# A change to a kernel

A Trainium2 kernel in raw Bass. Each change is traced through the code before it is run; then its result is given, and at the end why.

## The inputs

From the reference program:

~~~python
D_MODEL = 1024
BATCH = 1
SEQ = 256
DEPTH = 2
CHUNK = 64
Q_BLOCK = 128
N_A_LAYERS = DEPTH // 2
N_B_LAYERS = DEPTH - N_A_LAYERS
CONV_WIDTH = 31
D_FF = 4 * D_MODEL
N_HEADS = 8
QK_NOPE_DIM = 128
QK_ROPE_DIM = 64
QK_HEAD_DIM = QK_NOPE_DIM + QK_ROPE_DIM
V_HEAD_DIM = 128
Q_LORA_RANK = 384
KV_LORA_RANK = 256
ROPE_BASE = 10000.0
RMS_EPS = 1e-6
LN_EPS = 1e-5
HEAD_DIM = 64
ROPE_DIM = HEAD_DIM // 4
ROPE_THETA = 500000.0
N_FOX_HEADS = 8
N_DSA_HEADS = 8
N_MOBA_HEADS = D_MODEL // HEAD_DIM
DSA_KV_RANK = 128
DSA_NOPE_DIM = HEAD_DIM - ROPE_DIM
DSA_V_DIM = HEAD_DIM
N_IDX_HEADS = 4
IDX_DIM = 64
DSA_TOPK_MAX = 256
MOBA_BLOCK = 256
MOBA_TOPB_MAX = 3
D_FF_2 = 2816
CONV_WIDTH_2 = 3
MOBA_Q_CHUNK = 16
EPS = 1e-6
N_EVEN = (DEPTH + 1) // 2
N_ODD = DEPTH // 2
FOX_WIDTH = N_FOX_HEADS * HEAD_DIM
DSA_WIDTH = N_DSA_HEADS * HEAD_DIM
EVEN_IN_DIM = sum(EVEN_SIZES)
ODD_IN_DIM = 3 * N_MOBA_HEADS * HEAD_DIM
_drawn_inputs = setup_inputs
def setup_inputs(seed=0):
    out = dict(first_inputs(seed))
    for name, value in second_inputs(seed + 1).items():
        if name != "x":
            out[name + "_2"] = value
    return out
def setup_inputs(seed=0):
    import zlib
    import numpy as np
    out = dict(_drawn_inputs(seed))
    spreads = {}
    factors = {'conv_b_pw1': 2.865,
     'conv_ln_b': 2.749,
     'mla_q_norm_g': 3.315,
     'attn_norm_2': 8.0,
     'ffn_norm_2': 8.0,
     'final_norm_2': 2.91,
     'b_fox_f_2': 5.232,
     'g_ckv_2': 8.0,
     'w_uk_2': 2.951,
     'conv_b_2': 8.0}
    for name, (base, spread) in spreads.items():
        noise = np.random.default_rng([zlib.crc32(name.encode()), seed]).standard_normal(out[name].shape)
        drawn = base * np.exp(spread * noise) if base else spread * noise
        out[name] = __import__('jax').numpy.asarray(drawn.astype(out[name].dtype))
    for name, factor in factors.items():
        out[name] = (out[name] * factor).astype(out[name].dtype)
    return out
~~~

## The kernel

This version passes the check below. Parts that the changes do not touch are left out, as marked.

~~~python
from contextlib import ExitStack
import numpy as np
import concourse.bass as bass
from concourse import mybir
P = 128
D = 1024
T = 256
DC = D // P
TT = T // P
D_FF = 4096
FC = D_FF // P
D_FF2 = 2816
GC = D_FF2 // P
TAPS = 31
TAPS2 = 3
HEADS = 8
# ... lines 17 to 19 left out
HD = 64
ROPE2 = 16
IDX_HEADS = 4
# ... lines 23 to 26 left out
SW = 256.0
SX = 4.0
SF = 1.0
INV = 1.0 / (SW * SX)
INVF = 1.0 / (SW * SF)
# ... lines 32 to 34 left out
TAKEN = -3e38
RING = 4
# ... lines 37 to 43 left out
STREAM = [("pw1", 4), ("pw2", 2), ("ff1_0", 8), ("ff2_0", 8), ("kv", 1), ("dq", 1), ("ukv", 1), ("uq", 2),
          ("wo", 2), ("ff1_1", 8), ("ff2_1", 8), ("even", 6), ("oute", 2), ("up_0", 11), ("down_0", 8),
          ("odd", 6), ("outo", 2), ("up_1", 11), ("down_1", 8)]
FIRST = {}
UNITS = 0
for _name, _n in STREAM:
# ... lines 50 to 60 left out
for _name, _n in VECTORS:
# ... lines 62 to 66 left out
CCOLS = 0
for _name, _n in CONSTANTS:
    CCOL[_name] = CCOLS
    CCOLS += _n
NORMS = [("mix_pre_0", DC), ("mix_post_0", DC), ("ffn_pre_0", DC), ("ffn_post_0", DC), ("mix_pre_1", DC),
         ("kv_norm", KV_RANK // P), ("q_norm", Q_RANK // P), ("mix_post_1", DC), ("ffn_pre_1", DC),
         ("ffn_post_1", DC), ("attn_0", DC), ("g_ckv", 1), ("ffn2_0", DC), ("attn_1", DC), ("ffn2_1", DC),
# ... lines 74 to 83 stand in the diff
        found[name] = at
        at += NORM_CHUNKS.get(name, DC)
# ... lines 86 to 91 stand in the diff
    c = np.zeros((P, CCOLS), np.float32)
# ... lines 93 to 123 left out
def conformer_mla_fox_dsa_moba_kernel(nc, w_stream, vec_dram, const_dram, x_dram, pos_dram, out_dram):
    with ExitStack() as ctx:
        def sb(name, shape, dt=F32):
            return ctx.enter_context(nc.sbuf_tensor(name, shape, dt))
        def sem(name):
            return ctx.enter_context(nc.semaphore(name))
# ... lines 130 to 133 left out
        cst = sb("cst", [P, CCOLS])
        h = sb("h", [P, DC, T])
        m = sb("m", [P, DC, T])
        sq = sb("sq", [P, DC, T])
        xn = sb("xn", [P, DC, T])
        x_hi = sb("x_hi", [P, DC, T], F16)
        x_lo = sb("x_lo", [P, DC, T], F16)
        f_hi = sb("f_hi", [P, FC, T], F16)
        f_lo = sb("f_lo", [P, FC, T], F16)
# ... lines 143 to 149 stand in the diff
        sin2 = sb("sin2", [P, T])
        posi = sb("posi", [P, T], I32)
# ... lines 152 to 162 left out
        u_pad = f_hi[:].rearrange("p c t -> p (c t)").bitcast(F32)[:, 0:DC * (TAPS - 1 + T)].rearrange(
            "p (c t) -> p c t", c=DC)
        conv = xn
        ps = ctx.enter_context(nc.psum_tensor("ps", [P, 8, 512], F32))
        STAT = ps[:, 7, 0:T]
        def v(name, i=0, n=1):
            return vec[:, VCOL[name] + i:VCOL[name] + i + n]
        def k(name, n=None):
            n = n or dict(CONSTANTS)[name]
            return cst[:, CCOL[name]:CCOL[name] + n]
        loaded = sem("loaded")
        landed = [sem("landed_0"), sem("landed_1")]
# ... lines 175 to 180 stand in the diff
        scaled = sem("scaled")
        x_hi_ready = sem("x_hi_ready")
        x_lo_ready = sem("x_lo_ready")
        act_step = sem("act_step")
        dve_step = sem("dve_step")
        h_ready = {n: sem(f"h_ready_{n}") for n in ("mix_0", "ffn_0", "mix_1", "ffn_1", "oute", "down_0",
                                                   "outo", "down_1")}
        product = {n: sem(f"{n}_product") for n, _ in STREAM}
        drained = {n: sem(f"{n}_drained") for n, _ in STREAM if n not in h_ready}
        u_product = [sem(f"u_{i}_product") for i in range(2)]
        u_drained = [sem(f"u_{i}_drained") for i in range(2)]
# ... lines 192 to 196 left out
        glu = sem("glu")
        conv_ready = sem("conv_ready")
# ... lines 199 to 207 left out
        f_lo_ready = [sem(f"f_lo_ready_{i}") for i in range(2)]
# ... lines 209 to 212 left out
        p_hi_ready = [sem(f"p_hi_ready_{i}") for i in range(2)]
        p_lo_ready = [sem(f"p_lo_ready_{i}") for i in range(2)]
        swapped = sem("swapped")
        turned = sem("turned")
        tables = sem("tables")
        sines = sem("sines")
# ... lines 219 to 278 left out
        ROPE_AT = {"mla": 0, "even": 5, "odd": 13}
# ... lines 280 to 294 stand in the diff
                    load(i * 2 + 2 + s, s)
            for u in range(UNITS // 2 * 2, UNITS):
                sp.wait_ge(lo_split, 2 * (u - 2) + 2)
                load(u, u % 2)
            for c in range(DC):
                sp.wait_ge(out_written, c + 1)
                sp.dma_start(out_dram[:, c, :], xn[:, c, :]).then_inc(stored, 16)
            sp.wait_ge(stored, 16 * DC)
        @block.tensor
        def _(pe):
            def weights(s, o, n):
                return w_hi[:, s, o:o + n], w_lo[:, s, o:o + n]
            def features(out, s, o, kc, xh, xl, fresh=None):
                for c in range(kc):
                    if fresh:
                        fresh(c)
                    wh, wl = weights(s, o + P * c, P)
                    pe.matmul(out, wh, xh[:, c, :], start=(c == 0), stop=False)
                    pe.matmul(out, wh, xl[:, c, :], start=False, stop=False)
                    last = pe.matmul(out, wl, xh[:, c, :], start=False, stop=(c == kc - 1))
                return last
# ... lines 316 to 329 left out
            def normed(name):
                def fresh(c):
# ... lines 332 to 345 stand in the diff
                n = 0
# ... lines 347 to 362 left out
            def attention(kind):
# ... lines 364 to 366 left out
                for i in range(H + 3 + latent):
# ... lines 368 to 406 left out
                    if latent and 0 <= hd < H:
# ... lines 408 to 410 left out
                            pe.wait_ge(s["o_lo"], c - 1)
# ... lines 412 to 423 stand in the diff
                last = pe.matmul(STAT, k("ones"), sq[:, c, :], start=(c == 0), stop=(c == DC - 1))
            last.then_inc(ln_var, 1)
            linear("pw2", 4, DC, x_hi, x_lo, normed("layer_norm"))
            sums("mix_post_0")
# ... lines 428 to 434 stand in the diff
                    for s in range(2):
                        for j in range(4):
                            if j % 2 == 0:
# ... lines 438 to 453 stand in the diff
            linear("kv", 3, DC, f_hi, f_lo, normed("mix_pre_1"))
            pe.wait_ge(drained["kv"], 3)
            linear("dq", 3, DC, x_hi, x_lo, lambda c: pe.wait_ge(q_in_lo, c + 1))
# ... lines 457 to 551 left out
            linear("oute", 4, DC, x_hi, x_lo, fresh_o)
# ... lines 553 to 559 stand in the diff
                def unit(i, s):
                    for j in range(2):
                        pe.wait_ge(lo_split, i * 4 + (2 * (u0 + s) + j + 1))
# ... lines 563 to 569 stand in the diff
                with pe.Fori(0, units // 2) as i:
# ... lines 571 to 584 stand in the diff
            fresh = normed("attn_1")
# ... lines 586 to 605 left out
        def _(act):
            steps = [0]
            def chain(ins):
                steps[0] += 1
                ins.then_inc(act_step, 1)
                act.wait_ge(act_step, steps[0])
            def hi(g, s, at):
                o = HALF * (g % 2)
                act.wait_ge(landed[s], at)
                act.activation(w_hi[:, s, o:o + HALF], staged[:, s, o:o + HALF], ACT.Copy, scale=SW).then_inc(hi_split, 1)
            def split(g):
                if g < HALVES:
                    hi(g, g // 2 % 2, 16 * (g // 4 + 1))
            def squares(name, src, ready):
                for c in range(NORM_CHUNKS[name]):
# ... lines 621 to 627 stand in the diff
                base = SCALE_AT[name]
# ... lines 629 to 642 left out
            def attention(kind):
# ... lines 644 to 646 left out
                for i in range(H + 3 + latent):
# ... lines 648 to 671 left out
                    if 0 <= hd < H:
                        c, whole = out_of(kind, hd)
                        if whole:
                            act.wait_ge(o_up if latent else s["out"], hd + 1)
# ... lines 676 to 690 stand in the diff
                if j >= 2:
                    act.wait_ge(glu, j - 1)
                act.activation(m[:, 2 * (j % 2), :], ps[:, 2 * j % RING, 0:T], ACT.Sigmoid, bias=v("b_pw1", DC + j),
                               scale=INV).then_inc(drained["pw1"], 1)
                act.wait_ge(product["pw1"], 2 * j + 2)
# ... lines 696 to 701 stand in the diff
            act.wait_ge(ln_inverted, 1)
            act.activation(stat[:, 2, :], stat[:, 1, :], ACT.Sqrt).then_inc(ln_rooted, 1)
            for c in range(DC):
                act.wait_ge(ln_scaled, c + 1)
# ... lines 706 to 718 stand in the diff
                        act.wait_ge(product[one], i * 8 + (n + 1))
# ... lines 720 to 728 left out
                with act.Fori(0, dict(STREAM)[two] // 2) as i:
                    for s in range(2):
                        act.wait_ge(product[two], i * 2 + (s + 1))
# ... lines 732 to 738 stand in the diff
            root("mix_pre_1")
# ... lines 740 to 770 left out
            for n in range(12):
                evac("uq", n, qT[:, n, :])
                if n in (4, 9, 11):
                    split(2 * u0 + 4 + (4, 9, 11).index(n))
# ... lines 775 to 781 stand in the diff
            root("attn_0")
# ... lines 783 to 815 left out
            act.activation(ckvt[:].rearrange("p t r -> p (t r)"), ps[:, 2, 0:T], ACT.Copy).then_inc(ckv_rows, 1)
# ... lines 817 to 846 stand in the diff
                        act.wait_ge(product[down], i * 2 + (s + 1))
                        for e in range(2):
                            g = 2 * (u0 + s) + e + 4
                            if splits:
# ... lines 851 to 858 stand in the diff
            for n in range(16):
# ... lines 860 to 862 left out
            for n in range(16, 20):
                half, t = (n - 16) // 2, n % 2
                evac("odd", n, val[:, t, 512 * half:512 * half + 512], cols=512)
                if t:
                    split(2 * u0 + 8 + 2 * half + 4)
# ... lines 868 to 876 stand in the diff
            def step(ins):
                steps[0] += 1
                ins.then_inc(dve_step, 1)
                return steps[0]
            def chain(ins):
                dve.wait_ge(dve_step, step(ins))
            def lo(s, e, at):
                o = HALF * e
                dve.wait_ge(hi_split, at)
                dve.scalar_tensor_tensor(w_lo[:, s, o:o + HALF], staged[:, s, o:o + HALF], SW, w_hi[:, s, o:o + HALF],
                                         ALU.mult, ALU.subtract).then_inc(lo_split, 1)
            def split(g):
# ... lines 889 to 895 stand in the diff
            def x_lows(name, c, dst):
                dve.wait_ge(x_hi_ready, SPLIT_AT[name] + c + 1)
                dve.scalar_tensor_tensor(dst[1][:, c, :], xn[:, c, :], SX, dst[0][:, c, :], ALU.mult,
# ... lines 899 to 905 stand in the diff
                                                 ALU.mult).then_inc(scaled, 1)
# ... lines 907 to 913 stand in the diff
                        done.append(step(dve.scalar_tensor_tensor(m[:, c, :], m[:, c, :], v(name, c), stat[:, 2, :],
                                                                  ALU.mult, ALU.mult)))
                    if c:
                        dve.wait_ge(dve_step, done[c - 1])
                        dve.tensor_tensor(h[:, c - 1, :], h[:, c - 1, :], m[:, c - 1, :], ALU.add).then_inc(
                            h_ready[ready], 1)
# ... lines 920 to 927 stand in the diff
                        dve.tensor_scalar(m[:, n, :], ps[:, n % RING, 0:T], INV, v("b_pw2", n), ALU.mult,
# ... lines 929 to 942 stand in the diff
                c_tab, s_tab = (k("cos"), k("sin")) if name == "mla" else (cos2[:], sin2[:])
# ... lines 944 to 950 left out
            def attention(kind):
# ... lines 952 to 954 left out
                for i in range(H + 3 + latent):
# ... lines 956 to 978 left out
                    if 0 <= hd < H:
                        c, whole = out_of(kind, hd)
                        if whole:
                            n = c - spec["chunk0"]
                            b = n % 2 if latent else (7, 3)[n % 2]
# ... lines 984 to 1029 stand in the diff
            dve.wait_ge(ln_var, 1)
            chain(dve.tensor_scalar(stat[:, 0, :], STAT, 1.0 / D, LN_EPS, ALU.mult, ALU.add))
# ... lines 1032 to 1034 left out
            for c in range(DC + 1):
                if c < DC:
# ... lines 1037 to 1049 stand in the diff
                    for n in range(8):
# ... lines 1051 to 1058 left out
                        if n % 2 == 1:
# ... lines 1060 to 1070 stand in the diff
                invert(f"ffn_post_{layer}")
# ... lines 1072 to 1077 left out
                    dve.scalar_tensor_tensor(m[:, c, :], h[:, c, :], v("mix_pre_1", c), stat[:, 2, :], ALU.mult,
                                             ALU.mult).then_inc(q_in, 1)
# ... lines 1080 to 1099 left out
            for g in range(2 * FIRST["ukv"] + 4, 2 * FIRST["uq"] + 8):
# ... lines 1101 to 1107 stand in the diff
            invert("attn_0")
            scale("attn_0", h, "attn_0", (x_hi, x_lo))
            for g in range(2 * FIRST["even"] + 4, 2 * FIRST["oute"] + 4):
# ... lines 1111 to 1117 stand in the diff
            bias = v("b_fox", 0, HEADS)
# ... lines 1119 to 1153 left out
            for n in range(TOPK // 8):
# ... lines 1155 to 1162 left out
                dve.wait_ge(dve_step, last)
            chain(dve.tensor_scalar(sel[:], idx[:, TOPK // 8 % 2, :], TAKEN / 2, MASKED, ALU.is_gt, ALU.mult))
# ... lines 1165 to 1181 stand in the diff
                        dve.tensor_scalar(y, pad[:, j, 0:T], taps[0], b, ALU.mult, ALU.add).then_inc(g_tap[layer], 1)
                        dve.wait_ge(g_tap[layer], i * 8 + (2 * n + 1))
                        dve.scalar_tensor_tensor(y, pad[:, j, 1:1 + T], taps[1], y, ALU.mult, ALU.add).then_inc(
                            g_tap[layer], 1)
# ... lines 1186 to 1221 stand in the diff
            for g in range(2 * FIRST["odd"] + 4, 2 * FIRST["outo"] + 4):
# ... lines 1223 to 1232 stand in the diff
def columns(w):
# ... lines 1234 to 1244 left out
    def fill(name, chunks, per_unit, first=0):
# ... lines 1246 to 1254 left out
    for layer in range(2):
# ... lines 1256 to 1279 left out
    for layer in range(2):
# ... lines 1281 to 1294 left out
    for layer in range(2):
# ... lines 1296 to 1312 left out
def kernel(**inputs):
# ... lines 1314 to 1324 left out
    args = [nc.dram_tensor(n, x.shape, mybir.dt.from_np(x.dtype), kind="ExternalInput").ap() for n, x in arrays.items()]
    args.append(nc.dram_tensor("out", (P, DC, T), F32, kind="ExternalOutput").ap())
# ... lines 1327 to 1329 left out
~~~

## The check

Each version is built for the chip and then run in the instruction-level simulator with its race detector on. The run must end, and the outputs must be finite and agree with the reference within bounds. A version can fail by a data race, a semaphore race, a deadlock, NaN or inf, wrong values, a read of memory that it has not written, or a refusal by the build. The simulator fills memory that was never written with NaN and refuses most reads of bytes that still belong to an earlier tile.

## Change 1, to the kernel above

~~~diff
--- before.py
+++ after.py
@@ -74,10 +74,8 @@
          ("final", DC)]
 NORM_AT = {}
 NORM_CHUNKS = dict(NORMS)
-_at = 0
 for _i, (_name, _n) in enumerate(NORMS):
-    NORM_AT[_name] = (_i, _at)
-    _at += _n
+    NORM_AT[_name] = _i
 def _starts(names):
     at, found = 0, {}
     for name in names:
@@ -86,6 +84,10 @@
     return found
 SCALE_AT = _starts(["mix_pre_0", "ffn_pre_0", "mix_pre_1", "kv_norm", "q_norm", "ffn_pre_1", "attn_0", "g_ckv",
                     "ffn2_0", "attn_1", "ffn2_1"])
+SQUARE_AT = _starts(["mix_pre_0", "ffn_pre_0", "mix_pre_1", "kv_norm", "q_norm", "ffn_pre_1", "attn_0", "g_ckv"])
+ADDED_AT = _starts(["mix_post_0", "ffn_post_0", "mix_post_1", "ffn_post_1", "ffn2_0", "attn_1", "ffn2_1", "final"])
+CONV_VECTOR = (0, 2, 4, 6, 7)
+CONV_POOL = (1, 3, 5)
 SPLIT_AT = _starts(["mix_pre_0", "layer_norm", "ffn_pre_0", "mix_pre_1", "kv_norm", "q_norm", "ffn_pre_1", "attn_0",
                     "ffn2_0", "attn_1", "ffn2_1"])
 def constants():
@@ -143,7 +145,7 @@
         qT = sb("qT", [P, 12, T])
         kT = sb("kT", [P, 9, T])
         val = f_lo[:, FC // 2:, :].rearrange("p c t -> p (c t)").bitcast(F32).rearrange("p (t d) -> p t d", t=TT)
-        stat = sb("stat", [P, 3, T])
+        stat = sb("stat", [P, 4, T])
         tmp = sb("tmp", [P, 4, T])
         pad = sb("pad", [P, 2, TAPS2 - 1 + T])
         cos2 = sb("cos2", [P, T])
@@ -175,6 +177,13 @@
         hi_split = sem("hi_split")
         lo_split = sem("lo_split")
         squared = sem("squared")
+        m_squared = sem("m_squared")
+        m_added = sem("m_added")
+        x_loaded = sem("x_loaded")
+        pos_loaded = sem("pos_loaded")
+        conv_product = sem("conv_product")
+        conv_added = sem("conv_added")
+        conv_started = sem("conv_started")
         summed = sem("summed")
         inverted = sem("inverted")
         rooted = sem("rooted")
@@ -280,15 +289,15 @@
         block = ctx.enter_context(nc.Block())
         @block.sync
         def _(sp):
-            sp.dma_start(h[:], x_dram).then_inc(loaded, 16)
+            sp.dma_start(h[:], x_dram).then_inc(x_loaded, 16)
+            sp.dma_start(cst[:], const_dram).then_inc(loaded, 16)
             sp.dma_start(vec[:], vec_dram).then_inc(loaded, 16)
-            sp.dma_start(cst[:], const_dram).then_inc(loaded, 16)
-            sp.dma_start(posi[:], pos_dram).then_inc(loaded, 16)
             def load(u, s):
                 sp.dma_start(staged[:, s:s + 1, :], w_stream[bass.ds(u, 1)].rearrange("u p n -> p u n")).then_inc(
                     landed[s], 16)
             load(0, 0)
             load(1, 1)
+            sp.dma_start(posi[:], pos_dram).then_inc(pos_loaded, 16)
             with sp.Fori(0, UNITS // 2 - 1) as i:
                 for s in range(2):
                     sp.wait_ge(lo_split, i * 4 + 2 * s + 2)
@@ -332,14 +341,23 @@
                     pe.wait_ge(x_lo_ready, SPLIT_AT[name] + c + 1)
                 return fresh
             def sums(name):
-                i, base = NORM_AT[name]
+                i = NORM_AT[name]
                 n = NORM_CHUNKS[name]
                 if i:
                     pe.wait_ge(inverted, i)
+                if name in ADDED_AT:
+                    pe.wait_ge(m_added, ADDED_AT[name] + n)
+                    pe.matmul(STAT, k("ones"), stat[:, 3, :], start=True, stop=True).then_inc(summed, 1)
+                    return
                 for c in range(n):
-                    pe.wait_ge(squared, base + c + 1)
+                    pe.wait_ge(squared, SQUARE_AT[name] + c + 1)
                     last = pe.matmul(STAT, k("ones"), sq[:, c, :], start=(c == 0), stop=(c == n - 1))
                 last.then_inc(summed, 1)
+            def hidden(ready, n):
+                def fresh(c):
+                    if c % 8 == 0 or c == n - 2:
+                        pe.wait_ge(ready, n if c == n - 2 else min(c + 8, n - 2))
+                return fresh
             def linear(name, per_unit, kc, xh, xl, fresh, chunks=None):
                 u0 = FIRST[name]
                 units = dict(STREAM)[name]
@@ -412,12 +430,17 @@
                         r = 64 * (hd % 2)
                         pe.matmul(ps[r:r + 64, c % 2, 0:T], v("w_uv2", HD * hd, HD), tmp[:, hd % 2, :], start=True,
                                   stop=True).then_inc(o_up, 1)
-            pe.wait_ge(loaded, 64)
+            pe.wait_ge(loaded, 32)
             sums("mix_pre_0")
             linear("pw1", 4, DC, x_hi, x_lo, normed("mix_pre_0"))
-            for c in range(DC):
-                pe.wait_ge(conv_ready, c + 1)
-                last = pe.matmul(STAT, k("ones"), conv[:, c, :], start=(c == 0), stop=(c == DC - 1))
+            pe.wait_ge(inverted, 1)
+            order = CONV_VECTOR[:4] + CONV_POOL + CONV_VECTOR[4:]
+            for n, c in enumerate(order):
+                if c in CONV_VECTOR:
+                    pe.wait_ge(conv_ready, CONV_VECTOR.index(c) + 1)
+                else:
+                    pe.wait_ge(conv_added, (CONV_POOL.index(c) + 1) * (TAPS - 1))
+                last = pe.matmul(STAT, k("ones"), conv[:, c, :], start=(n == 0), stop=(n == DC - 1))
             last.then_inc(ln_mean, 1)
             for c in range(DC):
                 pe.wait_ge(ln_squared, c + 1)
@@ -428,7 +451,6 @@
             def mlp(layer):
                 sums(f"ffn_pre_{layer}")
                 one, two = f"ff1_{layer}", f"ff2_{layer}"
-                pe.wait_ge(x_lo_ready, SPLIT_AT[f"ffn_pre_{layer}"] + DC)
                 pe.sem_inc(drained[one], RING)
                 u0 = FIRST[one]
                 with pe.Fori(0, dict(STREAM)[one] // 2) as i:
@@ -438,16 +460,16 @@
                                 pe.wait_ge(lo_split, i * 4 + (2 * (u0 + s) + j // 2 + 1))
                             n = 4 * s + j
                             pe.wait_ge(drained[one], i * 8 + (n + 1))
-                            features(ps[:, n % RING, 0:T], (u0 + s) % 2, j * DC * P, DC, x_hi, x_lo).then_inc(
-                                product[one], 1)
-                pe.wait_ge(f_lo_ready[layer], FC)
+                            features(ps[:, n % RING, 0:T], (u0 + s) % 2, j * DC * P, DC, x_hi, x_lo,
+                                     None if n else normed(f"ffn_pre_{layer}")).then_inc(product[one], 1)
                 pe.sem_inc(drained[two], 2)
                 u0 = FIRST[two]
                 with pe.Fori(0, dict(STREAM)[two] // 2) as i:
                     for s in range(2):
                         pe.wait_ge(lo_split, i * 4 + (2 * (u0 + s) + 2))
                         pe.wait_ge(drained[two], i * 2 + (s + 1))
-                        features(ps[:, s, 0:T], (u0 + s) % 2, 0, FC, f_hi, f_lo).then_inc(product[two], 1)
+                        features(ps[:, s, 0:T], (u0 + s) % 2, 0, FC, f_hi, f_lo,
+                                 None if s else hidden(f_lo_ready[layer], FC)).then_inc(product[two], 1)
                 sums(f"ffn_post_{layer}")
             mlp(0)
             sums("mix_pre_1")
@@ -553,7 +575,6 @@
             def glu_mlp(layer):
                 sums(f"ffn2_{layer}")
                 up, down = f"up_{layer}", f"down_{layer}"
-                pe.wait_ge(x_lo_ready, SPLIT_AT[f"ffn2_{layer}"] + DC)
                 pe.sem_inc(drained[up], 2)
                 pe.sem_inc(u_drained[layer], 2)
                 u0, units = FIRST[up], dict(STREAM)[up]
@@ -563,7 +584,8 @@
                         n = 2 * s + j
                         sl = (u0 + s) % 2
                         pe.wait_ge(drained[up], i * 4 + (n + 1))
-                        features(ps[:, j, 0:T], sl, 2 * j * DC * P, DC, x_hi, x_lo).then_inc(product[up], 1)
+                        features(ps[:, j, 0:T], sl, 2 * j * DC * P, DC, x_hi, x_lo,
+                                 None if n else normed(f"ffn2_{layer}")).then_inc(product[up], 1)
                         pe.wait_ge(u_drained[layer], i * 4 + (n + 1))
                         features(ps[:, 2 + j, 0:T], sl, (2 * j + 1) * DC * P, DC, x_hi, x_lo).then_inc(
                             u_product[layer], 1)
@@ -571,14 +593,14 @@
                     unit(i, 0)
                     unit(i, 1)
                 unit(units // 2, 0)
-                pe.wait_ge(p_lo_ready[layer], GC)
                 pe.sem_inc(drained[down], 2)
                 u0 = FIRST[down]
                 with pe.Fori(0, dict(STREAM)[down] // 2) as i:
                     for s in range(2):
                         pe.wait_ge(lo_split, i * 4 + (2 * (u0 + s) + 2))
                         pe.wait_ge(drained[down], i * 2 + (s + 1))
-                        features(ps[:, s, 0:T], (u0 + s) % 2, 0, GC, f_hi, f_lo).then_inc(product[down], 1)
+                        features(ps[:, s, 0:T], (u0 + s) % 2, 0, GC, f_hi, f_lo,
+                                 None if s else hidden(p_lo_ready[layer], GC)).then_inc(product[down], 1)
             glu_mlp(0)
             sums("attn_1")
             u0 = FIRST["odd"]
@@ -621,7 +643,7 @@
                     ready(c)
                     act.activation(sq[:, c, :], src[:, c, :], ACT.Square).then_inc(squared, 1)
             def root(name):
-                i = NORM_AT[name][0]
+                i = NORM_AT[name]
                 act.wait_ge(inverted, i + 1)
                 act.activation(stat[:, 2, :], stat[:, 1, :], ACT.Sqrt).then_inc(rooted, 1)
             def his(name, dst):
@@ -676,15 +698,30 @@
                             n = c - spec["chunk0"]
                             b = n % 2 if latent else (7, 3)[n % 2]
                             act.activation(x_hi[:, c, :], ps[:, b, 0:T], ACT.Copy, scale=SX).then_inc(s["o_hi"], 1)
-            for g in range(4):
-                split(g)
-            act.wait_ge(loaded, 64)
-            act.wait_ge(tables, 1)
-            act.activation(tmp[:, 2, :], tmp[:, 0, :], ACT.Sin).then_inc(sines, 1)
-            act.activation(tmp[:, 3, :], tmp[:, 0, :], ACT.Sin, scale=0.5).then_inc(sines, 1)
+            act.wait_ge(x_loaded, 16)
             squares("mix_pre_0", h, lambda c: None)
             root("mix_pre_0")
+            split(0)
             his("mix_pre_0", x_hi)
+            for g in range(1, 4):
+                split(g)
+            act.wait_ge(loaded, 32)
+            todo = [(c, tap) for c in CONV_POOL for tap in range(TAPS)]
+            def taps(count, chunks):
+                for _ in range(count):
+                    if not todo or todo[0][0] >= chunks:
+                        return
+                    c, tap = todo.pop(0)
+                    if tap == 0:
+                        act.wait_ge(glu, c + 1)
+                        act.activation(conv[:, c, :], u_pad[:, c, 0:T], ACT.Identity, bias=v("b_dw", c),
+                                       scale=v("taps", c)).then_inc(conv_started, 1)
+                        continue
+                    n = CONV_POOL.index(c) * (TAPS - 1) + tap - 1
+                    if n >= 4:
+                        act.wait_ge(conv_added, n - 3)
+                    act.activation(tmp[:, n % 4, :], u_pad[:, c, tap:tap + T], ACT.Copy,
+                                   scale=v("taps", DC * tap + c)).then_inc(conv_product, 1)
             u0 = FIRST["pw1"]
             for j in range(DC):
                 act.wait_ge(product["pw1"], 2 * j + 1)
@@ -696,6 +733,9 @@
                 act.activation(m[:, 2 * (j % 2) + 1, :], ps[:, (2 * j + 1) % RING, 0:T], ACT.Identity,
                                bias=v("b_pw1", j), scale=INV).then_inc(drained["pw1"], 1)
                 split(2 * u0 + j + 4)
+                if j:
+                    taps(4, j)
+            taps(TAPS * len(CONV_POOL), DC)
             for c in range(DC):
                 act.wait_ge(ln_centred, c + 1)
                 act.activation(sq[:, c, :], conv[:, c, :], ACT.Square).then_inc(ln_squared, 1)
@@ -706,13 +746,16 @@
                 chain(act.activation(xn[:, c, :], xn[:, c, :], ACT.Silu, bias=v("ln_b", c), scale=v("ln_g", c)))
                 act.activation(x_hi[:, c, :], xn[:, c, :], ACT.Copy, scale=SX).then_inc(x_hi_ready, 1)
             behind("pw2", 4)
-            squares("mix_post_0", m, lambda c: act.wait_ge(drained["pw2"], c + 1))
             root("mix_post_0")
             def mlp(layer):
                 one, two = f"ff1_{layer}", f"ff2_{layer}"
                 squares(f"ffn_pre_{layer}", h, lambda c: act.wait_ge(h_ready[f"mix_{layer}"], c + 1))
                 root(f"ffn_pre_{layer}")
                 his(f"ffn_pre_{layer}", x_hi)
+                if layer == 0:
+                    act.wait_ge(tables, 1)
+                    act.activation(tmp[:, 2, :], tmp[:, 0, :], ACT.Sin).then_inc(sines, 1)
+                    act.activation(tmp[:, 3, :], tmp[:, 0, :], ACT.Sin, scale=0.5).then_inc(sines, 1)
                 u0 = FIRST[one]
                 with act.Fori(0, dict(STREAM)[one] // 2) as i:
                     for n in range(8):
@@ -732,7 +775,6 @@
                         for e in range(2):
                             g = 2 * (u0 + s) + e + 4
                             hi(g, g // 2 % 2, i * 16 + 16 * (g // 4 + 1))
-                squares(f"ffn_post_{layer}", m, lambda c: act.wait_ge(drained[two], 2 + c + 1))
                 root(f"ffn_post_{layer}")
             mlp(0)
             squares("mix_pre_1", h, lambda c: act.wait_ge(h_ready["ffn_0"], c + 1))
@@ -775,7 +817,6 @@
             split(2 * u0 + 7)
             attention("mla")
             behind("wo", 4)
-            squares("mix_post_1", m, lambda c: act.wait_ge(drained["wo"], c + 1))
             root("mix_post_1")
             mlp(1)
             squares("attn_0", h, lambda c: act.wait_ge(h_ready["ffn_1"], c + 1))
@@ -817,30 +858,36 @@
             attention("fox")
             attention("dsa")
             behind("oute", 4)
-            def glu_mlp(layer, name, last_stage):
+            def glu_mlp(layer, last_stage):
                 up, down = f"up_{layer}", f"down_{layer}"
-                squares(f"ffn2_{layer}", h, lambda c: act.wait_ge(h_ready[name], c + 1))
                 root(f"ffn2_{layer}")
                 his(f"ffn2_{layer}", x_hi)
                 u0, units = FIRST[up], dict(STREAM)[up]
-                def unit(i, s):
-                    for j in range(2):
-                        n = 2 * s + j
+                def pair(i, n, parts=(True, True)):
+                    old, new = parts
+                    j = n % 2
+                    if old:
+                        act.wait_ge(u_product[layer], i * 4 + n)
+                        g = 2 * u0 + n + 3
+                        hi(g, g // 2 % 2, i * 16 + 16 * (g // 4 + 1))
+                    if new:
                         act.wait_ge(product[up], i * 4 + (n + 1))
                         act.wait_ge(g_conv[layer], i * 4 + (n + 1))
                         act.activation(pad[:, j, TAPS2 - 1:TAPS2 - 1 + T], ps[:, j, 0:T], ACT.Copy, scale=INV).then_inc(
                             drained[up], 1)
+                    if old:
+                        act.wait_ge(u_drained[layer], i * 4 + (n + 2))
+                        act.activation(f_hi[:, bass.ds(i * 4 + (n - 1), 1), :], tmp[:, 3 - j:4 - j, :], ACT.Copy,
+                                       scale=SF).then_inc(p_hi_ready[layer], 1)
+                    if new:
                         act.wait_ge(g_conv[layer], i * 4 + (n + 3))
                         act.activation(tmp[:, j, :], tmp[:, j, :], ACT.Silu).then_inc(g_silu[layer], 1)
-                        act.wait_ge(u_drained[layer], i * 4 + (n + 3))
-                        act.activation(f_hi[:, bass.ds(i * 4 + n, 1), :], tmp[:, 2 + j:3 + j, :], ACT.Copy,
-                                       scale=SF).then_inc(p_hi_ready[layer], 1)
-                        g = 2 * (u0 + s) + j + 4
-                        hi(g, g // 2 % 2, i * 16 + 16 * (g // 4 + 1))
-                with act.Fori(0, units // 2) as i:
-                    unit(i, 0)
-                    unit(i, 1)
-                unit(units // 2, 0)
+                pair(0, 0, (False, True))
+                pair(0, 1)
+                with act.Fori(0, (GC - 2) // 4) as i:
+                    for n in range(2, 6):
+                        pair(i, n)
+                pair(0, GC, (True, False))
                 u0, units = FIRST[down], dict(STREAM)[down]
                 def pair(i, splits):
                     for s in range(2):
@@ -851,8 +898,7 @@
                                 hi(g, g // 2 % 2, i * 16 + 16 * (g // 4 + 1))
                 with act.Fori(0, units // 2 - last_stage) as i:
                     pair(i, True)
-            glu_mlp(0, "oute", 0)
-            squares("attn_1", h, lambda c: act.wait_ge(h_ready["down_0"], 2 + c + 1))
+            glu_mlp(0, 0)
             root("attn_1")
             his("attn_1", x_hi)
             u0 = FIRST["odd"]
@@ -868,9 +914,19 @@
                     split(2 * u0 + 8 + 2 * half + 5)
             attention("moba")
             behind("outo", 4)
-            glu_mlp(1, "outo", 1)
-            squares("final", h, lambda c: act.wait_ge(h_ready["down_1"], 2 + c + 1))
+            glu_mlp(1, 1)
             root("final")
+        @block.gpsimd
+        def _(pool):
+            n = 0
+            for q, c in enumerate(CONV_POOL):
+                pool.wait_ge(conv_started, q + 1)
+                for tap in range(1, TAPS):
+                    pool.wait_ge(conv_product, n + 1)
+                    if tap > 1:
+                        pool.wait_ge(conv_added, n)
+                    pool.tensor_tensor(conv[:, c, :], conv[:, c, :], tmp[:, n % 4, :], ALU.add).then_inc(conv_added, 1)
+                    n += 1
         @block.vector
         def _(dve):
             steps = [0]
@@ -889,7 +945,7 @@
                 if g < HALVES:
                     lo(g // 2 % 2, g % 2, g + 1)
             def invert(name):
-                i = NORM_AT[name][0]
+                i = NORM_AT[name]
                 dve.wait_ge(summed, i + 1)
                 chain(dve.tensor_scalar(stat[:, 0, :], STAT, 1.0 / (P * NORM_CHUNKS[name]), RMS_EPS, ALU.mult, ALU.add))
                 dve.reciprocal(stat[:, 1, :], stat[:, 0, :]).then_inc(inverted, 1)
@@ -899,7 +955,7 @@
                                          ALU.subtract).then_inc(x_lo_ready, 1)
             def scale(name, src, gain, dst):
                 n = NORM_CHUNKS[name]
-                dve.wait_ge(rooted, NORM_AT[name][0] + 1)
+                dve.wait_ge(rooted, NORM_AT[name] + 1)
                 for c in range(n + 1):
                     if c < n:
                         dve.scalar_tensor_tensor(xn[:, c, :], src[:, c, :], v(gain, c), stat[:, 2, :], ALU.mult,
@@ -907,7 +963,7 @@
                     if c:
                         x_lows(name, c - 1, dst)
             def post(name, ready):
-                dve.wait_ge(rooted, NORM_AT[name][0] + 1)
+                dve.wait_ge(rooted, NORM_AT[name] + 1)
                 done = []
                 for c in range(DC + 1):
                     if c < DC:
@@ -920,8 +976,16 @@
             def evac(name, n, dst, scale=INV):
                 dve.wait_ge(product[name], n + 1)
                 dve.tensor_scalar(dst, ps[:, n % RING, 0:T], scale, None, ALU.mult).then_inc(drained[name], 1)
-            def into_m(name):
+            def add_square(src, c, at, loop=None):
+                i, per = loop or (0, 0)
+                dve.tensor_tensor(sq[:, c:c + 1, :], src, src, ALU.mult).then_inc(m_squared, 1)
+                dve.wait_ge(m_squared, i * per + (at + 1))
+                if at:
+                    dve.wait_ge(m_added, i * per + at)
+                dve.tensor_tensor(stat[:, 3:4, :], stat[:, 3:4, :], sq[:, c:c + 1, :], ALU.add).then_inc(m_added, 1)
+            def into_m(name, norm):
                 u0 = FIRST[name]
+                chain(dve.memset(stat[:, 3, :], 0.0))
                 for n in range(DC):
                     if name == "pw2":
                         dve.wait_ge(product[name], n + 1)
@@ -929,14 +993,19 @@
                                           ALU.add).then_inc(drained[name], 1)
                     else:
                         evac(name, n, m[:, n, :])
+                    dve.wait_ge(drained[name], n + 1)
+                    add_square(m[:, n:n + 1, :], n % 2, ADDED_AT[norm] + n)
                     if n % 2:
                         split(2 * u0 + n // 2 + 4)
-            def into_h(name):
+            def into_h(name, norm):
                 u0 = FIRST[name]
+                chain(dve.memset(stat[:, 3, :], 0.0))
                 for n in range(DC):
                     dve.wait_ge(product[name], n + 1)
                     dve.scalar_tensor_tensor(h[:, n, :], ps[:, n % RING, 0:T], INV, h[:, n, :], ALU.mult,
                                              ALU.add).then_inc(h_ready[name], 1)
+                    dve.wait_ge(h_ready[name], n + 1)
+                    add_square(h[:, n:n + 1, :], n % 2, ADDED_AT[norm] + n)
                     if n % 2:
                         split(2 * u0 + n // 2 + 4)
             def ropes(name):
@@ -984,46 +1053,68 @@
                             dve.wait_ge(s["o_hi"], n + 1)
                             dve.scalar_tensor_tensor(x_lo[:, c, :], ps[:, b, 0:T], SX, x_hi[:, c, :], ALU.mult,
                                                      ALU.subtract).then_inc(s["o_lo"], 1)
-            for g in range(4):
+            def angles():
+                turn1 = 6.28125
+                turn2 = float((np.array([2 * np.pi - 6.28125], np.float32).view(np.uint32) & np.uint32(0xFFFFF000)).view(
+                    np.float32)[0])
+                turn3 = float(np.float32(2 * np.pi - 6.28125 - turn2))
+                whole = 1.5 * 2.0 ** 23
+                chain(dve.tensor_copy(sq[:, 0, :], posi[:]))
+                chain(dve.tensor_scalar(sq[:, 1, :], sq[:, 0, :], k("freq2"), None, ALU.mult))
+                chain(dve.tensor_scalar(sq[:, 2, :], sq[:, 1, :], float(1.0 / (2 * np.pi)), whole, ALU.mult, ALU.add))
+                chain(dve.tensor_scalar(sq[:, 3, :], sq[:, 2, :], whole, None, ALU.subtract))
+                chain(dve.scalar_tensor_tensor(sq[:, 1, :], sq[:, 3, :], -turn1, sq[:, 1, :], ALU.mult, ALU.add))
+                chain(dve.scalar_tensor_tensor(sq[:, 1, :], sq[:, 3, :], -turn2, sq[:, 1, :], ALU.mult, ALU.add))
+                chain(dve.scalar_tensor_tensor(sq[:, 1, :], sq[:, 3, :], -turn3, sq[:, 1, :], ALU.mult, ALU.add))
+                dve.tensor_scalar(tmp[:, 0, :], sq[:, 1, :], 3.1415925, -3.1415925, ALU.min, ALU.max).then_inc(tables, 1)
+                dve.wait_ge(sines, 2)
+                step(dve.tensor_scalar(sin2[:], tmp[:, 2, :], k("sign2"), None, ALU.mult))
+                chain(dve.tensor_tensor(cos2[:], tmp[:, 3, :], tmp[:, 3, :], ALU.mult))
+                chain(dve.tensor_scalar(cos2[:], cos2[:], -2.0, 1.0, ALU.mult, ALU.add))
+            dve.memset(pad[:], 0.0)
+            step(dve.memset(u_pad, 0.0))
+            dve.wait_ge(loaded, 32)
+            invert("mix_pre_0")
+            split(0)
+            scale("mix_pre_0", h, "mix_pre_0", (x_hi, x_lo))
+            for g in range(1, 4):
                 split(g)
-            dve.wait_ge(loaded, 64)
-            dve.memset(pad[:], 0.0)
-            chain(dve.memset(u_pad, 0.0))
-            turn1 = 6.28125
-            turn2 = float((np.array([2 * np.pi - 6.28125], np.float32).view(np.uint32) & np.uint32(0xFFFFF000)).view(
-                np.float32)[0])
-            turn3 = float(np.float32(2 * np.pi - 6.28125 - turn2))
-            whole = 1.5 * 2.0 ** 23
-            chain(dve.tensor_copy(sq[:, 0, :], posi[:]))
-            chain(dve.tensor_scalar(sq[:, 1, :], sq[:, 0, :], k("freq2"), None, ALU.mult))
-            chain(dve.tensor_scalar(sq[:, 2, :], sq[:, 1, :], float(1.0 / (2 * np.pi)), whole, ALU.mult, ALU.add))
-            chain(dve.tensor_scalar(sq[:, 3, :], sq[:, 2, :], whole, None, ALU.subtract))
-            chain(dve.scalar_tensor_tensor(sq[:, 1, :], sq[:, 3, :], -turn1, sq[:, 1, :], ALU.mult, ALU.add))
-            chain(dve.scalar_tensor_tensor(sq[:, 1, :], sq[:, 3, :], -turn2, sq[:, 1, :], ALU.mult, ALU.add))
-            chain(dve.scalar_tensor_tensor(sq[:, 1, :], sq[:, 3, :], -turn3, sq[:, 1, :], ALU.mult, ALU.add))
-            dve.tensor_scalar(tmp[:, 0, :], sq[:, 1, :], 3.1415925, -3.1415925, ALU.min, ALU.max).then_inc(tables, 1)
-            dve.wait_ge(sines, 2)
-            step(dve.tensor_scalar(sin2[:], tmp[:, 2, :], k("sign2"), None, ALU.mult))
-            chain(dve.tensor_tensor(cos2[:], tmp[:, 3, :], tmp[:, 3, :], ALU.mult))
-            chain(dve.tensor_scalar(cos2[:], cos2[:], -2.0, 1.0, ALU.mult, ALU.add))
-            invert("mix_pre_0")
-            scale("mix_pre_0", h, "mix_pre_0", (x_hi, x_lo))
+            lanes, waiting, behind_tap = [], list(CONV_VECTOR), {}
+            def taps(count, chunks):
+                for _ in range(count):
+                    while len(lanes) < 2 and waiting and waiting[0] < chunks:
+                        lanes.append([waiting.pop(0), 0])
+                    if not lanes:
+                        return
+                    c, tap = lanes[0]
+                    if tap == 0:
+                        dve.wait_ge(glu, c + 1)
+                        behind_tap[c] = step(dve.tensor_scalar(conv[:, c, :], u_pad[:, c, 0:T], v("taps", c),
+                                                               v("b_dw", c), ALU.mult, ALU.add))
+                    else:
+                        dve.wait_ge(dve_step, behind_tap[c])
+                        ins = dve.scalar_tensor_tensor(conv[:, c, :], u_pad[:, c, tap:tap + T], v("taps", DC * tap + c),
+                                                       conv[:, c, :], ALU.mult, ALU.add)
+                        if tap < TAPS - 1:
+                            behind_tap[c] = step(ins)
+                        else:
+                            ins.then_inc(conv_ready, 1)
+                    lanes[0][1] += 1
+                    if tap == TAPS - 1:
+                        lanes.pop(0)
+                    else:
+                        lanes.append(lanes.pop(0))
             u0 = FIRST["pw1"]
             for j in range(DC):
                 dve.wait_ge(drained["pw1"], 2 * j + 2)
                 dve.tensor_tensor(u_pad[:, j, TAPS - 1:TAPS - 1 + T], m[:, 2 * (j % 2), :], m[:, 2 * (j % 2) + 1, :],
                                   ALU.mult).then_inc(glu, 1)
                 split(2 * u0 + j + 4)
-            dve.wait_ge(glu, DC)
-            for c in range(DC):
-                chain(dve.tensor_scalar(conv[:, c, :], u_pad[:, c, 0:T], v("taps", c), v("b_dw", c), ALU.mult, ALU.add))
-                for tap in range(1, TAPS):
-                    ins = dve.scalar_tensor_tensor(conv[:, c, :], u_pad[:, c, tap:tap + T], v("taps", DC * tap + c),
-                                                   conv[:, c, :], ALU.mult, ALU.add)
-                    if tap < TAPS - 1:
-                        chain(ins)
-                ins.then_inc(conv_ready, 1)
+                if j:
+                    taps(7, j)
+            taps(TAPS * DC, DC)
             dve.wait_ge(ln_mean, 1)
+            dve.wait_ge(conv_ready, len(CONV_VECTOR))
             chain(dve.tensor_scalar(stat[:, 0, :], STAT, 1.0 / D, None, ALU.mult))
             for c in range(DC):
                 dve.tensor_tensor(conv[:, c, :], conv[:, c, :], stat[:, 0, :], ALU.subtract).then_inc(ln_centred, 1)
@@ -1037,13 +1128,15 @@
                     dve.tensor_tensor(conv[:, c, :], conv[:, c, :], stat[:, 2, :], ALU.mult).then_inc(ln_scaled, 1)
                 if c:
                     x_lows("layer_norm", c - 1, (x_hi, x_lo))
-            into_m("pw2")
+            into_m("pw2", "mix_post_0")
             invert("mix_post_0")
             post("mix_post_0", "mix_0")
             def mlp(layer):
                 one, two = f"ff1_{layer}", f"ff2_{layer}"
                 invert(f"ffn_pre_{layer}")
                 scale(f"ffn_pre_{layer}", h, f"ffn_pre_{layer}", (x_hi, x_lo))
+                if layer == 0:
+                    angles()
                 dve.sem_inc(f_squared[layer], 2)
                 u0 = FIRST[one]
                 with dve.Fori(0, dict(STREAM)[one] // 2) as i:
@@ -1060,11 +1153,14 @@
                             g = 2 * u0 + n // 2 + 4
                             lo(g // 2 % 2, g % 2, i * 4 + (g + 1))
                 u0 = FIRST[two]
+                chain(dve.memset(stat[:, 3, :], 0.0))
                 with dve.Fori(0, dict(STREAM)[two] // 2) as i:
                     for s in range(2):
                         dve.wait_ge(product[two], i * 2 + (s + 1))
-                        dve.tensor_scalar(m[:, bass.ds(i * 2 + s, 1), :], ps[:, s:s + 1, 0:T], INVF, None,
-                                          ALU.mult).then_inc(drained[two], 1)
+                        mc = m[:, bass.ds(i * 2 + s, 1), :]
+                        dve.tensor_scalar(mc, ps[:, s:s + 1, 0:T], INVF, None, ALU.mult).then_inc(drained[two], 1)
+                        dve.wait_ge(drained[two], i * 2 + (s + 3))
+                        add_square(mc, s, ADDED_AT[f"ffn_post_{layer}"] + s, (i, 2))
                         for e in range(2):
                             g = 2 * (u0 + s) + e + 4
                             lo(g // 2 % 2, e, i * 4 + (g + 1))
@@ -1101,7 +1197,7 @@
                 split(g)
             ropes("mla")
             attention("mla")
-            into_m("wo")
+            into_m("wo", "mix_post_1")
             invert("mix_post_1")
             post("mix_post_1", "mix_1")
             mlp(1)
@@ -1111,7 +1207,7 @@
                 split(g)
             ropes("even")
             invert("g_ckv")
-            dve.wait_ge(rooted, NORM_AT["g_ckv"][0] + 1)
+            dve.wait_ge(rooted, NORM_AT["g_ckv"] + 1)
             dve.scalar_tensor_tensor(kT[:, 5, :], kT[:, 4, :], v("g_ckv"), stat[:, 2, :], ALU.mult, ALU.mult).then_inc(
                 scaled, 1)
             gate = gates[:, :, 0:HEADS]
@@ -1165,17 +1261,21 @@
             chain(dve.tensor_tensor(sel[:], sel[:], k("causal"), ALU.add))
             attention("fox")
             attention("dsa")
-            into_h("oute")
+            into_h("oute", "ffn2_0")
             def glu_mlp(layer):
                 up, down = f"up_{layer}", f"down_{layer}"
                 invert(f"ffn2_{layer}")
                 scale(f"ffn2_{layer}", h, f"ffn2_{layer}", (x_hi, x_lo))
                 dve.sem_inc(g_conv[layer], 2)
                 u0, units = FIRST[up], dict(STREAM)[up]
-                def unit(i, s):
-                    for j in range(2):
-                        n = 2 * s + j
-                        y = tmp[:, j, :]
+                def pair(i, n, parts=(True, True)):
+                    old, new = parts
+                    j = n % 2
+                    y = tmp[:, j, :]
+                    if old:
+                        g = 2 * u0 + n + 3
+                        lo(g // 2 % 2, g % 2, i * 4 + (g + 1))
+                    if new:
                         dve.wait_ge(drained[up], i * 4 + (n + 3))
                         taps = [vec[:, bass.ds(i * 4 + (VCOL[f"taps2_{layer}"] + GC * q + n), 1)] for q in range(TAPS2)]
                         b = vec[:, bass.ds(i * 4 + (VCOL[f"b_cv_{layer}"] + n), 1)]
@@ -1186,36 +1286,41 @@
                         dve.wait_ge(g_tap[layer], i * 8 + (2 * n + 2))
                         dve.scalar_tensor_tensor(y, pad[:, j, 2:2 + T], taps[2], y, ALU.mult, ALU.add).then_inc(
                             g_conv[layer], 1)
+                    if old:
+                        dve.wait_ge(p_hi_ready[layer], i * 4 + n)
+                        at = bass.ds(i * 4 + (n - 1), 1)
+                        dve.scalar_tensor_tensor(f_lo[:, at, :], tmp[:, 3 - j:4 - j, :], SF, f_hi[:, at, :], ALU.mult,
+                                                 ALU.subtract).then_inc(p_lo_ready[layer], 1)
+                    if new:
                         dve.wait_ge(u_product[layer], i * 4 + (n + 1))
                         dve.wait_ge(g_silu[layer], i * 4 + (n + 1))
                         dve.scalar_tensor_tensor(tmp[:, 2 + j, :], ps[:, 2 + j, 0:T], INV, y, ALU.mult,
                                                  ALU.mult).then_inc(u_drained[layer], 1)
-                        dve.wait_ge(p_hi_ready[layer], i * 4 + (n + 1))
-                        dve.scalar_tensor_tensor(f_lo[:, bass.ds(i * 4 + n, 1), :], tmp[:, 2 + j:3 + j, :], SF,
-                                                 f_hi[:, bass.ds(i * 4 + n, 1), :], ALU.mult, ALU.subtract).then_inc(
-                            p_lo_ready[layer], 1)
-                        g = 2 * (u0 + s) + j + 4
-                        lo(g // 2 % 2, j, i * 4 + (g + 1))
-                with dve.Fori(0, units // 2) as i:
-                    unit(i, 0)
-                    unit(i, 1)
-                unit(units // 2, 0)
+                pair(0, 0, (False, True))
+                pair(0, 1)
+                with dve.Fori(0, (GC - 2) // 4) as i:
+                    for n in range(2, 6):
+                        pair(i, n)
+                pair(0, GC, (True, False))
                 u0, units = FIRST[down], dict(STREAM)[down]
-                def pair(i, splits):
+                chain(dve.memset(stat[:, 3, :], 0.0))
+                def down_pair(i, splits):
                     for s in range(2):
                         dve.wait_ge(product[down], i * 2 + (s + 1))
                         hc = h[:, bass.ds(i * 2 + s, 1), :]
                         dve.scalar_tensor_tensor(hc, ps[:, s:s + 1, 0:T], INVF, hc, ALU.mult, ALU.add).then_inc(
                             h_ready[down], 1)
+                        dve.wait_ge(h_ready[down], i * 2 + (s + 3))
+                        add_square(hc, s, ADDED_AT["final" if layer else "attn_1"] + s, (i, 2))
                         for e in range(2):
                             g = 2 * (u0 + s) + e + 4
                             if splits:
                                 lo(g // 2 % 2, e, i * 4 + (g + 1))
                 ends = layer == 1
                 with dve.Fori(0, units // 2 - ends) as i:
-                    pair(i, True)
+                    down_pair(i, True)
                 if ends:
-                    pair(units // 2 - 1, False)
+                    down_pair(units // 2 - 1, False)
             glu_mlp(0)
             invert("attn_1")
             scale("attn_1", h, "attn_1", (x_hi, x_lo))
@@ -1223,10 +1328,10 @@
                 split(g)
             ropes("odd")
             attention("moba")
-            into_h("outo")
+            into_h("outo", "ffn2_1")
             glu_mlp(1)
             invert("final")
-            dve.wait_ge(rooted, NORM_AT["final"][0] + 1)
+            dve.wait_ge(rooted, NORM_AT["final"] + 1)
             for c in range(DC):
                 dve.scalar_tensor_tensor(xn[:, c, :], h[:, c, :], v("final", c), stat[:, 2, :], ALU.mult,
                                          ALU.mult).then_inc(out_written, 1)
~~~

### Trace

1. The diff in order.
   - `NORM_AT` becomes a plain index; `SQUARE_AT`, `ADDED_AT`, `CONV_VECTOR` and `CONV_POOL` are new.
   - `stat` grows from 3 to 4 rows of T, 1 KiB per partition.
   - New semaphores: `m_squared`, `m_added`, `x_loaded`, `pos_loaded`, `conv_product`, `conv_added`, `conv_started`.
   - Sync: h moves to `x_loaded`, cst and vec stay on `loaded`, posi moves after `load(1, 1)` onto `pos_loaded`.
   - PE: `sums` gets a one-matmul branch on `stat[:, 3, :]`; `hidden` is added; the layer-norm sum is reordered; coarse waits in both MLPs become per-chunk waits.
   - ACT: startup order, convolution products into `tmp`, Sin moved into `mlp(0)`, some `squares` calls removed, gated MLP skewed.
   - Pool: new block adding `tmp` into `conv`.
   - DVE: `add_square`, `into_m` and `into_h` with a norm, `angles()`, two-lane `taps`, skewed gated MLP.

2. Startup loads. Does each reader wait for its own load? ACT has `act.wait_ge(x_loaded, 16)` before squaring h. DVE reads h in `scale` after `rooted`, which ACT raises after that wait. PE and DVE wait `loaded` 32, which is cst and vec together, and ACT waits 32 before its first `v(...)`. These three tensors are covered; posi is taken in step 8.

3. `add_square`. For `mix_post_0`, `ADDED_AT` is 0. Trip 0: square into sq slot 0, wait `m_squared` 1, add, `m_added` 1. Trip 1: slot 1, wait `m_squared` 2 and `m_added` 1, add. Trip 2 rewrites slot 0, whose reader was add 0, already waited for in trip 1. Last trip: `m_squared` 8, `m_added` 7. In the `ff2_0` loop, base is 8: i=0,s=0 waits `m_squared` 9 and `m_added` 8; i=3,s=1 waits 16 and 15. PE waits `ADDED_AT[name] + 8`, so 8 and then 16. Could the memset of `stat[:, 3, :]` overtake the matmul of the previous norm? DVE passed `summed` in `invert` for that norm, and the memset is chained before any add. This closes.

4. `drained` waits in those loops. `ff2` starts with `pe.sem_inc(drained[two], 2)`, so `i * 2 + (s + 3)` is chunk i*2+s written. `pw2` and `wo` use n+1 in `into_m`; the helper `linear` is only partly visible, and the old ACT `squares` used `c + 1` on the same semaphore, with an offset of `2 + c + 1` for `ff2`. The counts agree. For `down`, the old `2 + c + 1` on `h_ready` likewise matches `i * 2 + (s + 3)`.

5. `hidden`. With n=32: c=0 waits 8, c=8 waits 16, c=16 waits 24, c=24 waits 30, c=30 waits 32. With n=22: 8, 16, 20, then 22 at c=20. Every chunk is covered. It is used only at s=0, on every trip; s=1 follows in PE program order.

6. Convolution. ACT starts chunk 1 after `glu` 2, so `u_pad` is filled and the old xn has been consumed: DVE's `glu` depends on the pw1 products, whose matmuls waited for all of `x_lo_ready`. Product n goes to `tmp[:, n % 4, :]` after `conv_added` n-3, meaning add n-4 is done. Pool trip 0 waits `conv_started` 1 and `conv_product` 1; trip 1 waits `conv_product` 2 and `conv_added` 1; the last, n=89, waits 90 and 89. All operands are SBUF, so the Trainium skill's PSUM ban on GpSimd is kept. DVE lanes wait `behind_tap[c]`, and the last tap of chunks 0, 2, 4, 6, 7 raises `conv_ready`, up to 5. PE waits 30, 60, 90 on `conv_added` and 1 to 5 on `conv_ready`. DVE's centring waits `ln_mean`. No gap appears.

7. Skewed gated MLP. Does the skew deadlock or overwrite? Pair 0 does only new work, pair 1 does old for chunk 0, five loop trips cover n=2..21, and `pair(0, 22, (True, False))` finishes chunk 21. Splits use g = 2u0+n+3 for n=1..22, giving 2u0+4..2u0+25, the same set as before.
   At pair n, ACT's `hi` waits `u_product` n, when PE has left chunk n-1's half. ACT then waits `u_drained` n+2, which is the preset 2 plus n products, raised by DVE at the end of pair n-1 after ACT's silu there. DVE overwrites `tmp[:, 2 + j, :]` after having waited, at pair n-1, for `p_hi_ready` n-1, which is chunk n-2's reader. PE's preset of 2 lets it produce chunk n. Both engines advance, so the suspicion closes.

8. `angles()`. The first line is `chain(dve.tensor_copy(sq[:, 0, :], posi[:]))`. Who orders it after `sp.dma_start(posi[:], pos_dram).then_inc(pos_loaded, 16)`? The old DMA incremented `loaded`, and the old DVE waited `loaded` 64, all four loads, ahead of this copy. Now DVE waits `loaded` 32, raised by cst and vec alone. `pos_loaded` occurs in its creation and in the increment, and in no wait. Unshown lines belong to the unchanged text, where this name did not exist, so they cannot wait on it.

9. Could an indirect order supply it? The copy in `mlp(0)` comes after many units have passed through `landed`, whose loads were issued later on the same Sync queue. The Trainium skill states that DMA completion is not FIFO per issuing engine, and that only the full semaphore count, not an intermediate one, shows the bytes have landed. A later unit's `landed` therefore proves nothing about posi. Sync itself waits only on `lo_split`, `out_written` and `stored`. The write to posi and the read by DVE have no ordering edge, on any schedule. In time the transfer would most likely have landed long before, so stale or NaN values are unlikely; the missing order is what a race detector would report.

10. Sin placement and sq reuse around it. ACT waits `tables` 1 in layer 0 after `his`; DVE raises it after `scale` and then waits `sines` 2; neither needs the other earlier. sq was last read by PE for `ffn_pre_0`, and DVE passed `summed` for that. tmp's convolution users were finished before `ln_mean`. All clear.

11. Weighing. Counts, lanes and skewed pipelines hold where the printed lines reach. The one fault is the unwaited posi load, an unordered DMA write against a Vector read of the same SBUF bytes. It is present on every schedule, and it arises early, in the first `mlp`. A data race is the forecast, with some doubt only over whether the detector credits same-queue DMA order.

Verdict before the run: it fails with a data race (chance of passing: 7 in 100).

### Result

The version failed with a data race.

~~~text
PsumBankConflict: PSUM bank conflict (core 0): PE WRITE(ps) and the earlier Activation READ(ps) both use PSUM bank 0, partitions 0-31, and nothing orders them: the earlier instruction is Activation instruction #258 and engine PE is only synchronized with Activation instructions through #257.
Prior Instruction I-6001 : ACT Activation wait:S[f_squared_0]>=R[Activation_tmp_5936] out=[dt.float32@tmp_set:[[1024, 128], [1, 256]]] in=[dt.float32@ps_set:[[4096, 128], [1, 256]], 0, 0.0009765625, 0] func=ActivationFunctionType.Relu  update:S[ff1_0_drained]++1
Current Instruction I-1065 :  PE Matmult wait:S[f_lo_ready_0]>=8 out=[dt.float32@ps_set:[[4096, 128], [1, 256]]] in=[dt.float16@f_hi_set:[[8192, 128], [1, 256]], dt.float16@w_hi_set:[[8192, 128], [1, 128]]] start_tensor_calc=True stop_tensor_calc=False tile_size=(128, 128) tile_position=(0, 0) 
~~~

## Trying a fix

The message sets a PE write of bank 0, first matmul of `ff2_0` (it waits `f_lo_ready_0` 8), against an Activation Relu that reads bank 0 and raises `ff1_0_drained`. PE's last `ff1` wait is `drained[one]` 32; less the preset `RING` of 4, that frees chunks 0 to 27. Chunks 28 and 29 sit in banks 0 and 1, which `ff2` overwrites behind its own preset of 2. The removed `pe.wait_ge(f_lo_ready[layer], FC)` had ordered those reads; `hidden` starts at 8. The repair counts 30 reads, 34 on `drained[one]`; waiting there keeps `hidden`. The removed `p_lo_ready` wait leaves the same gap: PE waited `drained[up]` 22, chunks 20 and 21 need 24. Step 8's posi copy also lost its wait; this message does not report it, and `pos_loaded` closes it.

~~~diff
--- before.py
+++ after.py
@@ -463,4 +463,5 @@
                             features(ps[:, n % RING, 0:T], (u0 + s) % 2, j * DC * P, DC, x_hi, x_lo,
                                      None if n else normed(f"ffn_pre_{layer}")).then_inc(product[one], 1)
+                pe.wait_ge(drained[one], FC + RING - 2)
                 pe.sem_inc(drained[two], 2)
                 u0 = FIRST[two]
@@ -594,4 +595,5 @@
                     unit(i, 1)
                 unit(units // 2, 0)
+                pe.wait_ge(drained[up], GC + 2)
                 pe.sem_inc(drained[down], 2)
                 u0 = FIRST[down]
@@ -1060,4 +1062,5 @@
                 turn3 = float(np.float32(2 * np.pi - 6.28125 - turn2))
                 whole = 1.5 * 2.0 ** 23
+                dve.wait_ge(pos_loaded, 16)
                 chain(dve.tensor_copy(sq[:, 0, :], posi[:]))
                 chain(dve.tensor_scalar(sq[:, 1, :], sq[:, 0, :], k("freq2"), None, ALU.mult))
~~~

Counts 34 and 24 are reached by work that needs nothing later from PE, so neither wait can deadlock: the totals are 36 and 24. Banks 2 and 3 are not written by `ff2` or `down`, so their late readers do not matter. `pos_loaded` reaches 16 from a load issued early. The remaining risk is a second fault after `ff2_0`, in the skewed gated MLP or the later running square sums, which the first run never reached; their printed counts agree. Chance of passing: 84 in 100.

The patched version passed the check.

The run confirms that waits of 34 and 24 with the `pos_loaded` wait pass, though not on a chip. The first failure is cured; the `down` and posi hunks were not tested alone. `hidden` and the skew stay. Given up is a little overlap: PE awaits chunk 29 (in `down`, chunk 21) before writing bank 0, though only bank 1 needs it. The failing run did the posi copy before `ff2_0` unreported, so it does not show that hunk necessary.

## Why change 1 failed

The rule: the quadrants of a PSUM bank that a reader on another engine uses may be rewritten only after that reader is known to have finished, and an operand wait for the next phase orders that reader only if its count covers it.

Before the change the full counts of low parts did both jobs, since each low part follows its own chunk's drain. For `up` the printed lines show this order; for `ff1` the lines between the drain and the low part are left out, and the message shows only that the Relu raises `ff1_0_drained`.

On a chip the overlap could lose unread data, and the Trainium skill's PSUM page says same-bank overlap within a quadrant raises an error.

The trace in hindsight. The forecast named the right kind of failure, but by a wrong cause: steps 8 and 9 decided it on posi, and the message names bank 0.

Step 8 is right that nothing waits on `pos_loaded`. Step 9's "what a race detector would report" is false: DVE calls `angles()` before its ff1 loop, so the failing run had passed the posi copy when it stopped at `ff2_0`, and it reported no race there. Why the checker accepted the copy was not tested.

Step 9's "A later unit's `landed` therefore proves nothing about posi" is too strong. The Trainium skill's DMA page says that each engine's semaphore increment lands only after that engine's earlier writes, so a later load whose full count covers every engine that posi used does imply that posi has landed. The page's counterexample is a later load on fewer engines. Here the unit loads issued after posi are 128 partitions wide, which the page gives 16 engines, and DVE's `pw1` splits wait for them through `hi_split` before `angles()`. So step 9's "have no ordering edge, on any schedule" and step 11's "an unordered DMA write against a Vector read" are false as well. The `pos_loaded` wait in the patched version is the plain way to state the order.

Step 11's "The one fault is the unwaited posi load" is false. Step 5 tested `hidden` for operands only, and no step listed the second duty of the removed `f_lo_ready` and `p_lo_ready` waits.

To carry over. When a full-count wait before a matmul phase is replaced by per-chunk waits, check what else it ordered, especially whether the earlier phase's last readers of the PSUM banks being rewritten are still waited for.
